# A change to a kernel

A Trainium2 kernel in Tile for eight cores. Each change is traced through the code before it is run; then its result is given, and at the end why.

## The inputs

From the reference program:

~~~python
D_MODEL = 2048
BATCH = 1
SEQ = 512
DEPTH = 2
CTX_LEN = 256
GRID_W = 64
D_MIX = D_MODEL
POOL_WIDTH = D_MIX // 4
POOL_WINDOWS = (2, 4, 8, 16)
POOL_GROUPS = 4
FNET_WIDTH = D_MIX // 4
FNET_HEADS = 4
MLA_HEADS = 8
QK_NOPE_DIM = 128
QK_ROPE_DIM = 64
QK_HEAD_DIM = QK_NOPE_DIM + QK_ROPE_DIM
V_HEAD_DIM = 128
MLA_WIDTH = MLA_HEADS * V_HEAD_DIM
Q_LORA_RANK = D_MODEL // 4
KV_LORA_RANK = D_MODEL // 4
N_FREQ_PER_AXIS = QK_ROPE_DIM // 4
ROPE_THETA = 10000.0
EPS = 1e-6
Q_BLOCK = 128
SM_SCALE = QK_HEAD_DIM ** -0.5
OFF_POOL = 0
OFF_POOL_GATE = OFF_POOL + POOL_WIDTH
OFF_FNET = OFF_POOL_GATE + POOL_WIDTH
OFF_FNET_GATE = OFF_FNET + FNET_WIDTH
OFF_CQ = OFF_FNET_GATE + FNET_WIDTH
OFF_CKV = OFF_CQ + Q_LORA_RANK
OFF_KROPE = OFF_CKV + KV_LORA_RANK
OFF_MLA_GATE = OFF_KROPE + QK_ROPE_DIM
D_IN = OFF_MLA_GATE + MLA_WIDTH
kernel_name = 'hybrid_pool_fnet_mla_diffusion_block'
_drawn_inputs = setup_float32
def setup_float32(seed: int = 0) -> dict:
    key = jax.random.key(0)
    ks = jax.random.split(key, 20)
    f32 = jnp.float32
    nrm = lambda k, shape, s: jax.random.normal(k, shape, f32) * s
    gpc = POOL_WIDTH // POOL_GROUPS
    gfc = FNET_WIDTH // FNET_HEADS
    return {
        'x': nrm(ks[0], (BATCH, SEQ, D_MODEL), 1.0),
        'c': nrm(ks[1], (BATCH, D_MODEL), 1.0),
        'ctx': nrm(ks[2], (BATCH, CTX_LEN, D_MODEL), 1.0),
        'c_ctx': nrm(ks[3], (D_MODEL,), 1.0),
        'norm_w': 1.0 + nrm(ks[4], (DEPTH, D_MODEL), 0.02),
        'w_ada': nrm(ks[5], (DEPTH, D_MODEL, 3 * D_MODEL), 0.5 * D_MODEL ** -0.5),
        'b_ada': nrm(ks[6], (DEPTH, 3 * D_MODEL), 0.02),
        'w_in': nrm(ks[7], (DEPTH, D_MODEL, D_IN), D_MODEL ** -0.5),
        'pool_w': nrm(ks[8], (DEPTH, POOL_GROUPS, gpc, gpc), gpc ** -0.5),
        'pool_scale': 1.0 + nrm(ks[9], (DEPTH, POOL_WIDTH), 0.1),
        'fnet_w': nrm(ks[10], (DEPTH, FNET_HEADS, gfc, gfc), gfc ** -0.5),
        'q_norm_w': 1.0 + nrm(ks[11], (DEPTH, Q_LORA_RANK), 0.02),
        'w_uq': nrm(ks[12], (DEPTH, Q_LORA_RANK, MLA_HEADS * QK_HEAD_DIM), Q_LORA_RANK ** -0.5),
        'kv_norm_w': 1.0 + nrm(ks[13], (DEPTH, KV_LORA_RANK), 0.02),
        'w_ukv': nrm(ks[14], (DEPTH, KV_LORA_RANK, MLA_HEADS * (QK_NOPE_DIM + V_HEAD_DIM)), KV_LORA_RANK ** -0.5),
        'q_head_norm_w': 1.0 + nrm(ks[15], (DEPTH, QK_HEAD_DIM), 0.02),
        'k_head_norm_w': 1.0 + nrm(ks[16], (DEPTH, QK_HEAD_DIM), 0.02),
        'w_out': nrm(ks[17], (DEPTH, D_MIX, D_MODEL), D_MIX ** -0.5),
    }
def setup_float32(seed=0):
    import zlib
    import numpy as np
    out = dict(_drawn_inputs(seed))
    spreads = {}
    factors = {'ctx': 8.0,
     'c_ctx': 3.013,
     'norm_w': 8.0,
     'b_ada': 4.193,
     'pool_scale': 4.31,
     'q_norm_w': 8.0,
     'w_uq': 4.451,
     'kv_norm_w': 8.0,
     'q_head_norm_w': 8.0,
     'k_head_norm_w': 8.0}
    for name, (base, spread) in spreads.items():
        noise = np.random.default_rng([zlib.crc32(name.encode()), seed]).standard_normal(out[name].shape)
        drawn = base * np.exp(spread * noise) if base else spread * noise
        out[name] = __import__('jax').numpy.asarray(drawn.astype(out[name].dtype))
    for name, factor in factors.items():
        out[name] = (out[name] * factor).astype(out[name].dtype)
    return out
def setup_inputs():
    return {k: jnp.asarray(v).astype(jnp.bfloat16) for k, v in setup_float32(0).items()}
~~~

## The kernel

This version passes the check below. Parts that the changes do not touch are left out, as marked.

~~~python
import math
import numpy as np
import concourse.bass as bass
from concourse import mybir
F32 = mybir.dt.float32
F16 = mybir.dt.float16
BF = mybir.dt.bfloat16
ACT = mybir.ActivationFunctionType
ALU = mybir.AluOpType
AX = mybir.AxisListType
ALLC = ("core_a", "core_b", "hbm")
QUAD = ("core_b", "hbm")
NX, NCTX, NT = 512, 256, 768
D = 2048
EPS = 1e-6
HS = 2.0 ** -8
# ... lines 17 to 37 left out
    for n, dst in ((512, big), (256, small)):
# ... lines 39 to 47 left out
        dst[4, 0] = np.cos(ang) / np.sqrt(n)
        dst[4, 1] = -np.sin(ang) / np.sqrt(n)
# ... lines 50 to 91 left out
def kernel(tc, ins, outs):
    nc = tc.nc
    tab = {k: nc.inline_tensor(v, name="tab_" + k) for k, v in _tables().items()}
    pid = nc.partition_id()
# ... lines 96 to 100 left out
    V, S, P = nc.vector, nc.scalar, nc.tensor
    SYNC = mybir.DependencyInfo(mybir.DependencyClass.Sync, mybir.DependencyReason.DATA)
    queue = []
    def after(a, b):
        tc.add_manual_dep(a.ins, b.ins.name, SYNC, reason="pace the loads")
    def ld(out, in_, paced=True, start=None):
        d = nc.sync.dma_start(out=out, in_=in_)
        if start is not None:
            after(d, start)
        if paced:
            if len(queue) >= 2:
                after(d, queue[-2])
            queue.append(d)
        return d
    with tc.sbuf_pool(name="const", bufs=1) as cp, \
            tc.sbuf_pool(name="wts", bufs=1) as wp, \
            tc.sbuf_pool(name="act", bufs=1) as ap, \
# ... lines 118 to 125 stand in the diff
            with tc.collective(replica_groups=GROUP, shared_outs=[dst], sems=1, stream=stream) as cc:
                (recv,) = cc.sems
                inc = cc.remote_dma_broadcast_einops(dst, src, remote_sem=recv, repeat=pat)
                cc.wait_inc(recv, inc, acquire=[dst])
        def const_col(v, name):
# ... lines 131 to 141 stand in the diff
        def ada_rows(dst, b, l):
            for d in range(2):
# ... lines 144 to 156 stand in the diff
            b = 13 * l
            S.dma_start(out=rows2[b:b + 4, :], in_=ins["q_norm_w"][l].rearrange("(d p) -> d p", p=128))
            S.dma_start(out=rows2[b + 4:b + 8, :], in_=ins["kv_norm_w"][l].rearrange("(d p) -> d p", p=128))
            S.dma_start(out=rows2[b + 8:b + 9, :], in_=ins["q_head_norm_w"][l:l + 1, 0:128])
            S.dma_start(out=rows2[b + 9:b + 10, :], in_=ins["k_head_norm_w"][l:l + 1, 0:128])
            S.dma_start(out=rows2[b + 10:b + 11, 0:64], in_=ins["q_head_norm_w"][l:l + 1, 128:192])
            S.dma_start(out=rows2[b + 11:b + 12, 0:64], in_=ins["k_head_norm_w"][l:l + 1, 128:192])
            S.dma_start(out=rows2[b + 12:b + 13, :], in_=ins["pool_scale"][l:l + 1, :])
        win = [wp.tile([128, 16, 640], BF, name="win0", tag="win"), None]
        PART = {"c": 0, "u": 128, "g": 256, "m": 384}
        def load_win(l, part, paced=True, start=None):
            t = win[l]
            src = ins["w_in"][l].rearrange("(k p) j -> p k j", p=128)
            off = {"c": pid * 128 + OFF_C, "u": off_u, "g": off_u + 512, "m": pid * 128 + OFF_MG}
            if part != "k":
                o = PART[part]
                ld(t[:, :, o:o + 128], src[:, :, bass.ds(off[part], 128)], paced, start)
            else:
                ld(t[:, :, 512:576], src[:, :, OFF_KR:OFF_KR + 64], paced, start)
                kr = t[:, :, 512:576].rearrange("p k (h b j) -> p k h b j", h=2, b=2)
                ro = t[:, :, 576:640].rearrange("p k (h b j) -> p k h b j", h=2, b=2)
                for h in range(2):
                    V.tensor_copy(out=ro[:, :, h, 0, :], in_=kr[:, :, h, 1, :])
                    V.tensor_copy(out=ro[:, :, h, 1, :], in_=kr[:, :, h, 0, :])
# ... lines 181 to 189 left out
        def load_wout(l):
            t = wp.tile([128, 16, 256], BF, name="wout", tag="wout")
            ld(t[:], ins["w_out"][l].rearrange("(k p) j -> p k j", p=128))
            return t
        load_win(0, "c", False)
        c_eps = const_col(EPS, "c_eps")
        c_lnh = const_col(math.log(1.0 / HS), "c_lnh")
        c_qeps = const_col(QS * QS * EPS * EPS, "c_qeps")
        c_lnq = const_col(math.log(192 ** -0.5), "c_lnq")
        c_lncs = const_col(math.log(CS), "c_lncs")
# ... lines 200 to 205 stand in the diff
        V.tensor_copy(out=ident_f[:], in_=ident[:])
        ps = bank(BF)
        P.transpose(ps[:, 0:32], rows[0:32, :], ident_bf[0:32, 0:32])
        ccol = cp.tile([128, 32], F32, name="ccol")
        V.tensor_copy(out=ccol[:], in_=ps[:, 0:32])
        sc = cp.tile([128, 16, 2], F16, name="sc")
        e32 = cp.tile([128, 32], F32, name="e32")
        V.tensor_scalar(out=e32[:], in0=ccol[:], scalar1=-44.0, scalar2=None, op0=ALU.max)
        S.activation(e32[:], e32[:], ACT.Exp, scale=-1.0)
        V.tensor_scalar(out=e32[:], in0=e32[:], scalar1=1.0, scalar2=None, op0=ALU.add)
        V.reciprocal(e32[:], e32[:])
        V.tensor_tensor(out=sc[:].rearrange("p k v -> p v k"),
                        in0=ccol[:].rearrange("p (v k) -> p v k", v=2),
                        in1=e32[:].rearrange("p (v k) -> p v k", v=2), op=ALU.mult)
        xT = ap.tile([128, 2, NT], BF, name="xT")
# ... lines 221 to 234 left out
        def ada(w, groups, modc, acols):
            ps = bank()
            for g in groups:
                for k in range(16):
                    P.matmul(ps[:, 2 * g:2 * g + 2], w[:, k, g * 128:(g + 1) * 128], sc[:, k, :],
                             start=(k == 0), stop=(k == 15))
# ... lines 241 to 252 stand in the diff
                                scalar2=acols[:, 6 + d:7 + d], op0=ALU.add, op1=ALU.mult)
            V.tensor_scalar(out=acol[:], in0=acol[:], scalar1=HS, scalar2=None, op0=ALU.mult)
        def gate_cols(modc, gcol):
# ... lines 256 to 282 stand in the diff
                P.matmul(ps[:, t * 128:(t + 1) * 128], col[:, t:t + 1].to_broadcast([128, 128]), ident_f[:],
                         start=True, stop=True)
            S.activation(dst, ps[:, 0:256], ACT.Ln, scale=scale, bias=c_eps)
            if bias is None:
# ... lines 287 to 312 stand in the diff
            P.transpose(ps[:, 0:26], rows2[0:26, :], ident_bf[0:26, 0:26])
            V.tensor_copy(out=cols[:], in_=ps[:, 0:26])
        def prep(l, uq, ukv, pw):
            b = 13 * l
            wq = wp.tile([128, 4, 256], F16, name="wq", tag="wq", bufs=2)
            wkv = wp.tile([128, 4, 256], F16, name="wkv", tag="wkv", bufs=2)
            for k in range(4):
                V.tensor_scalar(out=wkv[:, k, :], in0=ukv[:, k, :], scalar1=cols[:, b + 4 + k:b + 5 + k],
# ... lines 321 to 336 left out
            rq = wp.tile([128, 768], F16, name="ropeq", tag="ropeq", bufs=2)
            V.tensor_scalar(out=rq[:], in0=rope, scalar1=wr[:, 0:1], scalar2=None, op0=ALU.mult)
            rk = wp.tile([128, 96], F16, name="ropekw", tag="ropekw", bufs=2)
            V.tensor_scalar(out=rk[:], in0=ropek[:], scalar1=wr[:, 1:2], scalar2=KS, op0=ALU.mult, op1=ALU.mult)
            wkq = cp.tile([128, 1], F32, name=f"wkq{l}")
# ... lines 342 to 344 left out
            P.matmul(ps[:, 0:128], chan[:, 1, :], pwh[:, 1, :], start=False, stop=True)
            P.matmul(ps[:, 128:256], chan[:, 2, :], pwh[:, 1, :], start=True, stop=True)
            rm = wp.tile([128, 256], F16, name="rm", tag="rm", bufs=2)
            V.tensor_copy(out=rm[:], in_=ps[:, 0:256])
            scol = cp.tile([128, 1], F32, name=f"scol{l}")
            V.scalar_tensor_tensor(out=scol[:], in0=cols[:, b + 12:b + 13], scalar=mask[:, 0:1], in1=mask[:, 1:2],
                                   op0=ALU.mult, op1=ALU.add)
# ... lines 352 to 373 stand in the diff
            L.kn = ap.tile([128, NT], F16, name="kn", tag="kn")
            L.kr = ap.tile([64, NT], F16, name="kr", tag="kr")
            L.vt = ap.tile([128, 6, 128], F16, name="vt", tag="vt")
            L.mg = ap.tile([128, NT], F16, name="mg", tag="mg")
            L.gg = ap.tile([128, NT], F16, name="gg", tag="gg")
            L.KR = ap.tile([128, 8, 96], F16, name="KR", tag="KR")
            L.vv = ap.tile([128, 6, 256], F16, name="vv", tag="vv")
            L.CA = {}
            return L
        def bias_cols(L, part):
# ... lines 384 to 390 stand in the diff
            L.bias[part] = bc
        def project(L, part, chunks):
            o = PART[part]
            ps = bank()
# ... lines 395 to 408 stand in the diff
        def bcol(L, part, chunks):
            v = 1 if chunks[0] == 0 else 0
            return L.bias[part][:, v:v + 1]
        def latent_mm(L, i):
            return project(L, "c", [i])
# ... lines 414 to 433 stand in the diff
            ps = bank()
            for k in range(16):
                P.matmul(ps[:, 0:96], L.w[:, k, 512:640], HK[:, k, :], start=(k == 0), stop=(k == 15))
            bk = L.bias["k"]
            krp = tp.tile([128, 96], F32, name="krp")
            V.tensor_tensor(out=krp[:], in0=ps[:, 0:96], in1=rsk[:], op=ALU.mult)
            V.tensor_scalar(out=krp[:, 0:32], in0=krp[:, 0:32], scalar1=bk[:, 1:2], scalar2=None, op0=ALU.add)
# ... lines 441 to 446 left out
        def rotary_fold(L, krw, ks):
            ps = bank()
            P.matmul(ps[0:64, 0:96], fold, krw[:], start=True, stop=True)
            V.tensor_copy(out=ks[0:64, :], in_=ps[0:64, 0:96])
            exchange(L.KR[:], ks[:], "R p f -> S p R f", "kr")
        def mixer_in(L, chunks):
            ps = project(L, "u", chunks)
            t, n, o = scaled(L, ps, chunks)
            S.activation(L.uT[:, o:o + n], t[:, 0:n], ACT.Identity, bias=bcol(L, "u", chunks))
        def gate(L, part, chunks, g, cs):
# ... lines 457 to 463 stand in the diff
            if cs:
                S.activation(e[:, 0:n], e[:, 0:n], ACT.Exp, scale=-1.0, bias=c_lncs)
            else:
                S.activation(e[:, 0:n], e[:, 0:n], ACT.Exp, scale=-1.0)
            V.scalar_tensor_tensor(out=g[:, o:o + n], in0=t[:, 0:n], scalar=bc, in1=e[:, 0:n],
# ... lines 469 to 481 stand in the diff
            S.activation(skv[64:128, :].rearrange("p (r f) -> p r f", r=8), L.KR[64:128, :, 32 * i:32 * i + 32],
# ... lines 483 to 489 stand in the diff
            V.tensor_tensor(out=s1[:], in0=k1[:], in1=k1[:], op=ALU.mult)
            return k1, s1, skv
        def keys_norm(L, i, k1, s1, skv, wkq):
            pa = bank()
            P.matmul(pa[:, 0:256], ones_bf[:], s1[:], start=True, stop=False)
            P.matmul(pa[:, 0:256], ones_bf[64:128, :], skv[64:128, :], start=False, stop=True)
            rr = tp.tile([128, 256], F32, name="rr", bufs=2)
            S.activation(rr[:], pa[:, 0:256], ACT.Ln, scale=1.0 / 192, bias=c_eps)
            S.activation(rr[:], rr[:], ACT.Exp, scale=-0.5)
            V.scalar_tensor_tensor(out=L.kn[:, tok(i)], in0=k1[:], scalar=wkq[:, 0:1], in1=rr[:],
                                   op0=ALU.mult, op1=ALU.mult)
            V.scalar_tensor_tensor(out=L.kr[:, tok(i)].rearrange("p (r f) -> p r f", r=8),
                                   in0=L.KR[0:64, :, 32 * i:32 * i + 32], scalar=1.0 / KS,
                                   in1=rr[0:64, :].rearrange("p (r f) -> p r f", r=8), op0=ALU.mult, op1=ALU.mult)
        def values(L, i, wkv):
            ps = bank()
            for t in range(2):
                for k in range(4):
                    P.matmul(ps[:, t * 128:(t + 1) * 128], L.C[i][:, 4 + k, t * 128:(t + 1) * 128],
                             wkv[:, k, 128:256], start=(k == 0), stop=(k == 3))
            for t in range(2):
                S.activation(L.vt[:, 2 * i + t, :], ps[:, t * 128:(t + 1) * 128], ACT.Copy,
                             scale=L.zcol[i][:, t:t + 1])
        def queries(L, i, wq, rq):
# ... lines 514 to 520 stand in the diff
            S.activation(s1[:], ps[:, 0:256], ACT.Square)
            S.activation(s2[:], ps[0:64, 256:512], ACT.Square)
            qt = tp.tile([128, 256], F16, name="qt", bufs=2)
            V.tensor_tensor(out=qt[:], in0=ps[:, 256:512], in1=rq[:, tok(i)], op=ALU.mult)
            V.tensor_copy(out=L.qn[:, tok(i)], in_=ps[:, 0:256])
            return s1, s2, qt
        def queries_norm(L, i, s1, s2, qt):
            ps = bank()
            for t in range(2):
                P.matmul(ps[:, t:t + 1], s1[:, t * 128:(t + 1) * 128], ones_bf[:, 0:1], start=True, stop=False)
                P.matmul(ps[:, t:t + 1], s2[:, t * 128:(t + 1) * 128], ones_bf[0:64, 0:1], start=False, stop=True)
            pf = bank()
            P.matmul(pf[0:64, 0:256], fold, qt[:], start=True, stop=True)
            V.tensor_copy(out=L.qr[:, tok(i)], in_=pf[0:64, 0:256])
            qsc = cp.tile([128, 2], F32, name=f"qsc{L.l}{i}")
            V.scalar_tensor_tensor(out=qsc[:], in0=L.zq[i][:], scalar=192 * QS * QS * EPS / 512, in1=ps[:, 0:2],
                                   op0=ALU.mult, op1=ALU.add)
            S.activation(qsc[:], qsc[:], ACT.Ln, scale=1.0 / 192, bias=c_qeps)
# ... lines 539 to 565 stand in the diff
        def att_values(L, j, PT, nk):
            i, h = j // 2, j % 2
            ps = bank()
            for k in range(nk // 128):
                P.matmul(ps[:, 0:128], L.vt[:, k, :], PT[:, k * 128:(k + 1) * 128],
                         start=(k == 0), stop=(k == nk // 128 - 1))
            if h == 0:
                L.cm = tp.tile([128, 256], F16, name="cm", bufs=2)
            V.tensor_tensor(out=L.cm[:, h * 128:h * 128 + 128], in0=ps[:, 0:128],
                            in1=L.mg[:, j * 128:j * 128 + 128], op=ALU.mult)
            if h == 1:
                M = ap.tile([128, 8, 256], F16, name="CM", tag=f"C{i}")
# ... lines 578 to 597 stand in the diff
                P.matmul(ps[:, 0:256], L.uT[:, s * 128:(s + 1) * 128], rm[:], start=True, stop=True)
                S.activation(L.vv[:, s, :], ps[:, 0:256], ACT.Identity)
        def mix_tokens(L, seg, scol):
            lo, n = ((0, 256), (256, 512))[seg]
            ns = n // 128
            ps = bank()
# ... lines 604 to 623 left out
        def out_last(L, i, wo, xdst, o):
            v = 1 if i == 0 else 0
            gcol = mods[L.l][2]
            for d in range(2):
                ps = L.acc[d]
                for k in range(8):
                    P.matmul(ps[:, 0:256], wo[:, 8 + k, d * 128:(d + 1) * 128], L.CM[i][:, k, :],
# ... lines 631 to 653 stand in the diff
        ld(com[:], tab["com"][:])
        perm = com[0:64, 0:128]
        fold = com[:, 128:192]
        rope = com[:, 192:960]
        ropek = cp.tile([128, 96], F16, name="ropek")
        S.dma_start(out=ropek[:], in_=tab["ropek"][bass.ds(pid, 1)].rearrange("o p j -> p (o j)"))
        mask = cp.tile([128, 2], F32, name="mask")
        S.dma_start(out=mask[:], in_=tab["mask"][bass.ds(pid, 1)].rearrange("o p j -> p (o j)"))
        chan = cp.tile([128, 3, 128], F16, name="chan")
        S.dma_start(out=chan[:], in_=tab["chan"][bass.ds(pid, 1)].rearrange("o p a j -> p (o a) j"))
        row_loads(0)
        row_loads(1)
        mix0 = load_mix(0)
        load_win(0, "m")
        load_win(0, "g")
        lbig = cp.tile([128, 2, 4, 512], F16, name="lbig")
        lsm = cp.tile([128, 2, 2, 256], F16, name="lsm")
        for a in range(2):
            ld(lbig[:, a], tab["big"][bass.ds(var, 1), a].rearrange("o (t p) j -> p (o t) j", p=128))
            ld(lsm[:, a], tab["small"][bass.ds(var, 1), a].rearrange("o (t p) j -> p (o t) j", p=128))
        load_ada(0, wada0, 2)
# ... lines 675 to 717 stand in the diff
            gate(L, "m", chunks, L.mg, True)
        def g_gate(L, chunks):
# ... lines 720 to 731 stand in the diff
                load_ada(1, more["wada1"], g)
        def ada1(groups):
            if "acols1" not in more:
# ... lines 735 to 782 stand in the diff
            xo = tp.tile([128, 2, 256], BF, name="xo", bufs=2)
            out_last(B, i, wout1, xo, 0)
            ot = tp.tile([128, 2, 256], BF, name="ot", bufs=2)
            for t in range(2):
                ps = bank(BF)
                for d in range(2):
                    P.transpose(ps[:, d * 128:(d + 1) * 128], xo[:, d, t * 128:(t + 1) * 128], ident_bf[:])
# ... lines 790 to 794 left out
~~~

## The check

Each version is built for the chip and then run in the instruction-level simulator with its race detector on. The run must end, and the outputs must be finite and agree with the reference within bounds. A version can fail by a data race, a semaphore race, a deadlock, NaN or inf, wrong values, a read of memory that it has not written, or a refusal by the build. The simulator fills memory that was never written with NaN and refuses most reads of bytes that still belong to an earlier tile. Tile gives a tile its slot at its first write; tiles of one tag take their slots in the order in which the code first writes them, while other ready work may be reordered; a deadlock over slots is found when the kernel is built.

## Change 1, to the kernel above

~~~diff
--- before.py
+++ after.py
@@ -118,8 +118,7 @@
             tc.sbuf_pool(name="tmp", bufs=1) as tp, \
             tc.psum_pool(name="ps", bufs=4) as pp, \
             tc.psum_pool(name="psw", bufs=2) as pw2, \
-            tc.manual_schedule(engines={mybir.EngineType.PE}):
-        S.preload_act_table_set("natural_log_exp_and_others")
+            tc.manual_schedule(engines={mybir.EngineType.PE, mybir.EngineType.Activation, mybir.EngineType.DVE}):
         def bank(dt=F32):
             return pp.tile([128, 512 if dt == F32 else 1024], dt, name="bank", tag="bank")
         def exchange(dst, src, pat, stream):
@@ -131,11 +130,6 @@
             t = cp.tile([128, 1], F32, name=name)
             V.memset(t[:], v)
             return t[:, 0:1]
-        ident = cp.tile([128, 128], F16, name="ident")
-        ld(ident[:], tab["ident"][:], False)
-        x_sb = tp.tile([128, 6, 256], BF, name="x_sb", tag="e")
-        ld(x_sb[:, 0:2, :], ins["ctx"][0].rearrange("(t p) d -> p t d", p=128), False)
-        ld(x_sb[:, 2:6, :], ins["x"][0].rearrange("(t p) d -> p t d", p=128), False)
         rows = cp.tile([40, 128], BF, name="rows")
         S.dma_start(out=rows[0:16, :], in_=ins["c"].rearrange("b (k p) -> (b k) p", p=128))
         S.dma_start(out=rows[16:32, :], in_=ins["c_ctx"].rearrange("(k p) -> k p", p=128))
@@ -144,13 +138,19 @@
                 S.dma_start(out=dst[b + 3 * d:b + 3 * d + 3, :],
                             in_=ins["b_ada"][l].rearrange("(k x) -> k x", k=3)[:, bass.ds(pid * 256 + d * 128, 128)])
             S.dma_start(out=dst[b + 6:b + 8, :], in_=ins["norm_w"][l].rearrange("(d p) -> d p", p=128))
+        ident = cp.tile([128, 128], F16, name="ident")
+        ld(ident[:], tab["ident"][:], False)
+        x_sb = tp.tile([128, 6, 256], BF, name="x_sb", tag="e")
+        ld(x_sb[:, 0:2, :], ins["ctx"][0].rearrange("(t p) d -> p t d", p=128), False)
+        ld(x_sb[:, 2:6, :], ins["x"][0].rearrange("(t p) d -> p t d", p=128), False)
+        ada_rows(rows, 32, 0)
+        S.preload_act_table_set("natural_log_exp_and_others")
         def load_ada(l, t, g, paced=True, start=None):
             src = ins["w_ada"][l].rearrange("(k p) (g x) -> p k g x", p=128, g=3)
             ld(t[:, :, g * 256:(g + 1) * 256], src[:, :, g, bass.ds(pid * 256, 256)], paced, start)
         wada0 = wp.tile([128, 16, 768], BF, name="wada", tag="wada")
         load_ada(0, wada0, 1, False)
         load_ada(0, wada0, 0, False)
-        ada_rows(rows, 32, 0)
         rows2 = cp.tile([26, 128], BF, name="rows2")
         V.memset(rows2[:], 0.0)
         def row_loads(l):
@@ -200,6 +200,8 @@
         c_one = const_col(1.0, "c_one")
         ones_bf = cp.tile([128, 128], BF, name="ones_bf")
         V.memset(ones_bf[:], 1.0)
+        fill_bf = cp.tile([128, 512], BF, name="fill_bf")
+        V.memset(fill_bf[:], 0.0)
         ident_bf = cp.tile([128, 128], BF, name="ident_bf")
         V.tensor_copy(out=ident_bf[:], in_=ident[:])
         ident_f = cp.tile([128, 128], F32, name="ident_f")
@@ -241,12 +243,6 @@
             for g in groups:
                 V.tensor_scalar(out=modc[:, g, :], in0=ps[:, 2 * g:2 * g + 2], scalar1=acols[:, g:g + 1],
                                 scalar2=None, op0=ALU.add)
-        def send_shift(l):
-            shs = tp.tile([128, 4], F16, name="shs")
-            V.tensor_copy(out=shs[:], in_=mods[l][0][:, 0:2, :].rearrange("p d v -> p (d v)"))
-            SH = ap.tile([128, 8, 4], F16, name="SH", tag=f"SH{l}")
-            exchange(SH[:], shs[:], "R p f -> S p R f", "sh")
-            return SH
         def scale_cols(modc, acol, acols):
             for d in range(2):
                 V.tensor_scalar(out=acol[:, d, :], in0=modc[:, 2 + d, :], scalar1=1.0,
@@ -256,27 +252,35 @@
             V.tensor_scalar(out=gcol[:], in0=modc[:, 4:6, :], scalar1=1.0 / CS, scalar2=None, op0=ALU.mult)
         def tok(i):
             return slice(256 * i, 256 * i + 256)
-        def send_h(l, i, xsrc):
-            acol = mods[l][1]
-            v = 1 if i == 0 else 0
-            hs = tp.tile([128, 2, 256], F16, name="hs", bufs=2)
-            for d in range(2):
-                V.tensor_scalar(out=hs[:, d, :], in0=xsrc[:, d, tok(i)], scalar1=acol[:, d, v:v + 1],
-                                scalar2=None, op0=ALU.mult)
-            H = ap.tile([128, 8, 2, 256], F16, name="H", tag=f"H{i}")
-            exchange(H[:], hs[:], "R p d f -> S p R d f", f"h{i}")
-            return H
-        def token_sums(parts, i, name):
+        def token_sums(parts, dst):
             ps = bank()
             for t in range(2):
                 for j, sq in enumerate(parts):
                     P.matmul(ps[:, t:t + 1], sq[:, t * 128:(t + 1) * 128], ones_bf[:, 0:1],
                              start=(j == 0), stop=(j == len(parts) - 1))
-            own = tp.tile([128, 2], F32, name="own" + name, bufs=2)
-            V.tensor_copy(out=own[:], in_=ps[:, 0:2])
-            alls = ap.tile([128, 8, 2], F32, name="all" + name, tag=f"all{name}{i}")
-            exchange(alls[:], own[:], "R p f -> S p R f", f"s{name}{i}")
-            return alls
+            V.tensor_copy(out=dst, in_=ps[:, 0:2])
+        def h_squares(i, xsrc):
+            parts = []
+            for d in range(2):
+                sq = tp.tile([128, 256], BF, name=f"sqx{d}", bufs=2)
+                S.activation(sq[:], xsrc[:, d, tok(i)], ACT.Square)
+                parts.append(sq)
+            hs = tp.tile([128, 520], F16, name="hs", bufs=3)
+            token_sums(parts, hs[:, 512:516].bitcast(F32))
+            return hs
+        def h_send(l, i, xsrc, hs, shift):
+            modc, acol, _ = mods[l]
+            v = 1 if i == 0 else 0
+            for d in range(2):
+                V.tensor_scalar(out=hs[:, d * 256:d * 256 + 256], in0=xsrc[:, d, tok(i)],
+                                scalar1=acol[:, d, v:v + 1], scalar2=None, op0=ALU.mult)
+            if shift:
+                V.tensor_copy(out=hs[:, 516:520], in_=modc[:, 0:2, :].rearrange("p d v -> p (d v)"))
+            else:
+                V.memset(hs[:, 516:520], 0.0)
+            H = ap.tile([128, 8, 520], F16, name="H", tag=f"H{i}")
+            exchange(H[:], hs[:], "R p f -> S p R f", f"h{i}")
+            return H
         def spread(col, dst, scale, bias):
             ps = bank()
             for t in range(2):
@@ -287,26 +291,24 @@
                 S.activation(dst, dst, ACT.Exp, scale=-0.5)
             else:
                 S.activation(dst, dst, ACT.Exp, scale=-0.5, bias=bias)
-        def x_stats(i, xsrc):
-            parts = []
-            for d in range(2):
-                sq = tp.tile([128, 256], BF, name=f"sqx{d}", bufs=2)
-                S.activation(sq[:], xsrc[:, d, tok(i)], ACT.Square)
-                parts.append(sq)
-            return token_sums(parts, i, "x")
-        def make_rstd(alls, rstd, i):
+        def make_rstd(L, i):
             col = tp.tile([128, 2], F32, name="rcol", bufs=2)
-            V.tensor_reduce(out=col[:], in_=alls[:].rearrange("p r t -> p t r"), op=ALU.add, axis=AX.X)
-            spread(col, rstd[:, tok(i)], 1.0 / D, c_lnh)
+            V.tensor_reduce(out=col[:], in_=L.H[i][:, :, 512:516].bitcast(F32).rearrange("p r t -> p t r"),
+                            op=ALU.add, axis=AX.X)
+            spread(col, L.rstd[:, tok(i)], 1.0 / D, c_lnh)
+        def warm(ps, n):
+            for _ in range(n):
+                P.matmul(ps[:, 0:512], ones_bf[:], fill_bf[:], start=True, stop=True)
         mods = [(cp.tile([128, 6, 2], F32, name=f"modc{l}"), cp.tile([128, 2, 2], F32, name=f"acol{l}"),
                  cp.tile([128, 2, 2], F32, name=f"gcol{l}")) for l in range(2)]
+        hs0 = [h_squares(i, xT) for i in range(3)]
         acols0 = ada_cols(rows, 32, 0)
         ada(wada0, (2, 3), mods[0][0], acols0)
         scale_cols(mods[0][0], mods[0][1], acols0)
-        H0s = [send_h(0, i, xT) for i in range(3)]
+        H0s = [h_send(0, 0, xT, hs0[0], False)]
         ada(wada0, (0, 1), mods[0][0], acols0)
-        SH0 = send_shift(0)
-        allx0 = [x_stats(i, xT) for i in range(3)]
+        H0s.append(h_send(0, 1, xT, hs0[1], True))
+        H0s.append(h_send(0, 2, xT, hs0[2], False))
         cols = cp.tile([128, 26], F32, name="cols")
         def wide_cols():
             ps = bank(BF)
@@ -352,22 +354,20 @@
             return wq, wkv, rq, rk, wkq, rm, scol
         class Layer:
             pass
-        def start_layer(l, H, SH, xT):
+        def start_layer(l, H, shift, xT):
             L = Layer()
-            L.l, L.H, L.SH, L.xT = l, H, SH, xT
+            L.l, L.H, L.shift, L.xT = l, H, shift, xT
             L.full = l == 0
             L.w = win[l]
             L.b = 13 * l
             L.rstd = ap.tile([128, NT], F32, name="rstd", tag="rstd")
             L.bias = {}
             L.C = [None] * 3
-            L.allc = [None] * 3
             L.CM = [None] * 3
             L.qsc = [None] * 3
             L.zq = [None] * 3
             L.zcol = [None] * 3
             L.sbc = ap.tile([128, NT], F32, name="sbc", tag="sbc")
-            L.cs = ap.tile([128, NT], F16, name="cs", tag="cs")
             L.uT = ap.tile([128, NT], F16, name="uT", tag="uT")
             L.qn = ap.tile([128, NT], F16, name="qn", tag="qn")
             L.qr = ap.tile([64, NT], F16, name="qr", tag="qr")
@@ -384,7 +384,7 @@
             ps = bank()
             o = 512 if part == "k" else PART[part]
             for k in range(16):
-                P.matmul(ps[:, 0:2], L.w[:, k, o:o + 128], L.SH[:, k // 2, 2 * (k % 2):2 * (k % 2) + 2],
+                P.matmul(ps[:, 0:2], L.w[:, k, o:o + 128], L.H[L.shift][:, k // 2, 516 + 2 * (k % 2):518 + 2 * (k % 2)],
                          start=(k == 0), stop=(k == 15))
             bc = cp.tile([128, 2], F32, name=f"bc{part}{L.l}")
             V.tensor_copy(out=bc[:], in_=ps[:, 0:2])
@@ -395,14 +395,14 @@
             first = None
             for j, i in enumerate(chunks):
                 for k in range(16):
-                    m = P.matmul(ps[:, j * 256:j * 256 + 256], L.w[:, k, o:o + 128], L.H[i][:, k // 2, k % 2, :],
+                    m = P.matmul(ps[:, j * 256:j * 256 + 256], L.w[:, k, o:o + 128], L.H[i][:, k // 2, 256 * (k % 2):256 * (k % 2) + 256],
                                  start=(k == 0), stop=(k == 15))
                     first = first or m
             L.first = first
             return ps
         def scaled(L, ps, chunks):
             n = 256 * len(chunks)
-            t = tp.tile([128, 512], F32, name="t", bufs=3)
+            t = tp.tile([128, 512], F32, name="t", bufs=2)
             o = 256 * chunks[0]
             V.tensor_tensor(out=t[:, 0:n], in0=ps[:, 0:n], in1=L.rstd[:, o:o + n], op=ALU.mult)
             return t, n, o
@@ -414,20 +414,21 @@
         def latent_out(L, i, ps):
             t, n, o = scaled(L, ps, [i])
             bc = bcol(L, "c", [i])
-            S.activation(L.cs[:, tok(i)], t[:, 0:n], ACT.Identity, bias=bc)
-            C = ap.tile([128, 8, 256], F16, name="C", tag=f"C{i}")
-            exchange(C[:], L.cs[:, tok(i)], "R p f -> S p R f", f"c{i}")
-            L.C[i] = C
+            cs = tp.tile([128, 260], F16, name="cs", bufs=3)
             sq = tp.tile([128, 256], BF, name="sqc", bufs=2)
             S.activation(sq[:], t[:, 0:n], ACT.Square, bias=bc)
-            return sq
-        def latent_sums(L, i, sq):
-            L.allc[i] = token_sums([sq], i, "c")
+            S.activation(cs[:, 0:256], t[:, 0:n], ACT.Identity, bias=bc)
+            return cs, sq
+        def latent_send(L, i, cs, sq):
+            token_sums([sq], cs[:, 256:260].bitcast(F32))
+            C = ap.tile([128, 8, 260], F16, name="C", tag=f"C{i}")
+            exchange(C[:], cs[:], "R p f -> S p R f", f"c{i}")
+            L.C[i] = C
         def rotary(L, rk):
             HK = tp.tile([128, 16, 96], F16, name="HK", tag="e")
             for i in range(3):
-                V.tensor_copy(out=HK[:, :, 32 * i:32 * i + 32],
-                              in_=L.H[i][:].rearrange("p r d f -> p (r d) f")[:, :, bass.ds(pid * 32, 32)])
+                V.tensor_copy(out=HK[:, :, 32 * i:32 * i + 32].rearrange("p (r d) f -> p r d f", d=2),
+                              in_=L.H[i][:, :, 0:512].rearrange("p r (d f) -> p r d f", d=2)[:, :, :, bass.ds(pid * 32, 32)])
             rsk = tp.tile([128, 96], F32, name="rsk")
             for i in range(3):
                 V.tensor_copy(out=rsk[:, 32 * i:32 * i + 32], in_=L.rstd[:, bass.ds(pid * 32 + 256 * i, 32)])
@@ -457,7 +458,7 @@
             ps = project(L, part, chunks)
             t, n, o = scaled(L, ps, chunks)
             bc = bcol(L, part, chunks)
-            e = tp.tile([128, 512], F32, name="e", tag="e2", bufs=2)
+            e = tp.tile([128, 512], F32, name="e", tag="e2")
             V.tensor_scalar(out=e[:, 0:n], in0=t[:, 0:n], scalar1=bc, scalar2=-44.0, op0=ALU.add, op1=ALU.max)
             S.activation(e[:, 0:n], e[:, 0:n], ACT.Exp, scale=-1.0)
             S.activation(e[:, 0:n], e[:, 0:n], ACT.Ln, bias=c_one)
@@ -469,13 +470,13 @@
                                    op0=ALU.add, op1=ALU.mult)
         def latent_norms(L, i):
             zc = tp.tile([128, 2], F32, name="zc", bufs=2)
-            V.tensor_reduce(out=zc[:], in_=L.allc[i][:, 4:8, :].rearrange("p r t -> p t r"), op=ALU.add, axis=AX.X)
+            V.tensor_reduce(out=zc[:], in_=L.C[i][:, 4:8, 256:260].bitcast(F32).rearrange("p r t -> p t r"), op=ALU.add, axis=AX.X)
             spread(zc, L.sbc[:, tok(i)], 1.0 / 512, None)
             zcol = cp.tile([128, 2], F32, name=f"zcol{L.l}{i}")
             S.activation(zcol[:], zc[:], ACT.Ln, scale=1.0 / 512, bias=c_eps)
             S.activation(zcol[:], zcol[:], ACT.Exp, scale=-0.5)
             zq = cp.tile([128, 2], F32, name=f"zq{L.l}{i}")
-            V.tensor_reduce(out=zq[:], in_=L.allc[i][:, 0:4, :].rearrange("p r t -> p t r"), op=ALU.add, axis=AX.X)
+            V.tensor_reduce(out=zq[:], in_=L.C[i][:, 0:4, 256:260].bitcast(F32).rearrange("p r t -> p t r"), op=ALU.add, axis=AX.X)
             L.zcol[i], L.zq[i] = zcol, zq
         def keys(L, i, wkv, wkq):
             skv = tp.tile([128, 256], BF, name="skv", bufs=2)
@@ -483,7 +484,7 @@
                          ACT.Square)
             pk = bank()
             for k in range(4):
-                P.matmul(pk[:, 0:256], wkv[:, k, 0:128], L.C[i][:, 4 + k, :], start=(k == 0), stop=(k == 3))
+                P.matmul(pk[:, 0:256], wkv[:, k, 0:128], L.C[i][:, 4 + k, 0:256], start=(k == 0), stop=(k == 3))
             k1 = tp.tile([128, 256], F16, name="k1", bufs=3)
             V.tensor_tensor(out=k1[:], in0=pk[:, 0:256], in1=L.sbc[:, tok(i)], op=ALU.mult)
             s1 = tp.tile([128, 256], BF, name="s1", bufs=3)
@@ -514,7 +515,7 @@
             ps = bank()
             for h in range(2):
                 for k in range(4):
-                    P.matmul(ps[:, 256 * h:256 * h + 256], wq[:, k, 128 * h:128 * h + 128], L.C[i][:, k, :],
+                    P.matmul(ps[:, 256 * h:256 * h + 256], wq[:, k, 128 * h:128 * h + 128], L.C[i][:, k, 0:256],
                              start=(k == 0), stop=(k == 3))
             s1 = tp.tile([128, 256], BF, name="s1", bufs=3)
             s2 = tp.tile([64, 256], BF, name="s2", bufs=2)
@@ -539,27 +540,34 @@
             S.activation(qsc[:], qsc[:], ACT.Exp, scale=-0.5, bias=c_lnq)
             L.qsc[i] = qsc
         def att_scores(L, j):
-            i = j // 2
-            nk = 256 if i == 0 else 768
+            nk = 256 if j < 2 else 768
             q = slice(j * 128, j * 128 + 128)
             wt = pw2.tile([128, 1024], F32, name="wide", tag="wide")
             for o in range(0, nk, 512):
                 n = min(512, nk - o)
                 P.matmul(wt[:, o:o + n], L.qn[:, q], L.kn[:, o:o + n], start=True, stop=False)
                 P.matmul(wt[:, o:o + n], L.qr[:, q], L.kr[:, o:o + n], start=False, stop=True)
-            mx = tp.tile([128, 4], F32, name="mx", bufs=3)
+            return wt, nk
+        def att_max(L, j, wt, nk):
+            mx = tp.tile([128, 4], F32, name="mx", bufs=4)
             V.tensor_reduce(out=mx[:, 0:1], in_=wt[:, 0:nk], op=ALU.max, axis=AX.X)
-            sc = L.qsc[i][:, j % 2:j % 2 + 1]
+            sc = L.qsc[j // 2][:, j % 2:j % 2 + 1]
             V.tensor_scalar(out=mx[:, 1:2], in0=mx[:, 0:1], scalar1=sc, scalar2=-1.0, op0=ALU.mult, op1=ALU.mult)
-            pt = tp.tile([128, 768], F16, name="pt", bufs=2)
+            return mx
+        def att_exp(L, j, wt, nk, mx):
+            sc = L.qsc[j // 2][:, j % 2:j % 2 + 1]
+            pt = tp.tile([128, 768], F16, name="pt", bufs=3)
             S.activation(pt[:, 0:nk], wt[:, 0:nk], ACT.Exp, scale=sc, bias=mx[:, 1:2], accum_out=mx[:, 2:3])
+            return pt
+        def att_norm(pt, nk, mx):
             V.reciprocal(mx[:, 3:4], mx[:, 2:3])
             V.tensor_scalar(out=pt[:, 0:nk], in0=pt[:, 0:nk], scalar1=mx[:, 3:4], scalar2=None, op0=ALU.mult)
-            return pt, nk
-        def att_turn(L, j, pt, nk):
+        def att_turn(pt, nk):
             ps = bank(F16)
             for k in range(nk // 128):
                 P.transpose(ps[:, k * 128:(k + 1) * 128], pt[:, k * 128:(k + 1) * 128], ident[:])
+            return ps
+        def att_copy(ps, nk):
             PT = tp.tile([128, 768], F16, name="PT", bufs=2)
             S.activation(PT[:, 0:nk], ps[:, 0:nk], ACT.Copy)
             return PT
@@ -578,20 +586,35 @@
                 exchange(M[:], L.cm[:], "R p f -> S p R f", f"m{i}")
                 L.CM[i] = M
         def attention(L, tiles, fill):
-            st, tr = {}, {}
-            def filler():
-                if fill:
-                    fill.pop(0)()
             n = len(tiles)
-            for a in range(n + 2):
-                if a < n:
-                    st[a] = att_scores(L, tiles[a])
-                if 0 <= a - 1 < n:
-                    filler()
-                    tr[a - 1] = att_turn(L, tiles[a - 1], *st[a - 1])
-                if 0 <= a - 2 < n:
-                    filler()
-                    att_values(L, tiles[a - 2], tr[a - 2], st[a - 2][1])
+            wt, mx, pt, PT = {}, {}, {}, {}
+            def scores(a):
+                wt[a] = att_scores(L, tiles[a])
+            def top(a):
+                mx[a] = att_max(L, tiles[a], *wt[a])
+            def expo(a):
+                pt[a] = att_exp(L, tiles[a], *wt[a], mx[a])
+            for a in range(min(2, n)):
+                scores(a)
+                top(a)
+                expo(a)
+            for a in range(n):
+                nk = wt[a][1]
+                ahead = a + 2 < n
+                if ahead:
+                    scores(a + 2)
+                att_norm(pt[a], nk, mx[a])
+                ps = att_turn(pt[a], nk)
+                if ahead:
+                    top(a + 2)
+                PT[a] = att_copy(ps, nk)
+                if ahead:
+                    expo(a + 2)
+                for f in fill.get(a, ()):
+                    f()
+                if a:
+                    att_values(L, tiles[a - 1], PT[a - 1], wt[a - 1][1])
+            att_values(L, tiles[n - 1], PT[n - 1], wt[n - 1][1])
         def mix_channels(L, tiles, rm):
             for s in tiles:
                 ps = bank()
@@ -631,23 +654,28 @@
                              start=False, stop=(k == 7))
                 V.scalar_tensor_tensor(out=xdst[:, d, o:o + 256], in0=ps[:, 0:256], scalar=gcol[:, d, v:v + 1],
                                        in1=L.xT[:, d, tok(i)], op0=ALU.mult, op1=ALU.add)
-        def all_latents(L, between=None):
-            prev = None
+        def latents(L):
+            ps, st = {}, {}
             for i in range(3):
-                ps = latent_mm(L, i)
-                if between and i in between:
-                    between[i]()
-                make_rstd(L.allx[i], L.rstd, i)
-                sq = latent_out(L, i, ps)
-                if prev is not None:
-                    latent_sums(L, *prev)
-                prev = (i, sq)
-            return prev
-        A = start_layer(0, H0s, SH0, xT)
-        A.allx = allx0
-        bias_cols(A, "c")
-        ps0 = latent_mm(A, 0)
-        start = A.first
+                ps[i] = latent_mm(L, i)
+                if i == 0:
+                    first = L.first
+                    if L.shift == 0:
+                        bias_cols(L, "c")
+                make_rstd(L, i)
+                if i > 0:
+                    if i == 1 and L.shift == 1:
+                        bias_cols(L, "c")
+                        st[0] = latent_out(L, 0, ps[0])
+                    latent_send(L, i - 1, *st[i - 1])
+                if i > 0 or L.shift == 0:
+                    st[i] = latent_out(L, i, ps[i])
+            bias_cols(L, "k")
+            latent_send(L, 2, *st[2])
+            return first
+        A = start_layer(0, H0s, 1, xT)
+        warm(bank(), 20)
+        start = latents(A)
         load_win(0, "k", True, start)
         load_win(0, "u", True, start)
         com = cp.tile([128, 128 + 64 + 768], F16, name="com")
@@ -675,43 +703,6 @@
         wout0 = load_wout(0)
         rows3 = cp.tile([8, 128], BF, name="rows3")
         ada_rows(rows3, 0, 1)
-        make_rstd(A.allx[0], A.rstd, 0)
-        sq0 = latent_out(A, 0, ps0)
-        ps1 = latent_mm(A, 1)
-        make_rstd(A.allx[1], A.rstd, 1)
-        sq1 = latent_out(A, 1, ps1)
-        latent_sums(A, 0, sq0)
-        ps2 = latent_mm(A, 2)
-        make_rstd(A.allx[2], A.rstd, 2)
-        sq2 = latent_out(A, 2, ps2)
-        latent_sums(A, 1, sq1)
-        bias_cols(A, "k")
-        wide_cols()
-        latent_sums(A, 2, sq2)
-        prep0 = prep(0, *mix0)
-        wq, wkv, rq, rk, wkq, rm, scol = prep0
-        kk = rotary(A, rk)
-        bias_cols(A, "u")
-        mixer_in(A, [0])
-        rotary_fold(A, *kk)
-        mixer_in(A, [1, 2])
-        def kqv(L, pr, fill, qchunks):
-            wq, wkv, rq, rk, wkq, rm, scol = pr
-            def filler():
-                if fill:
-                    fill.pop(0)()
-            for i in range(3):
-                latent_norms(L, i)
-                a = keys(L, i, wkv, wkq)
-                values(L, i, wkv)
-                filler()
-                keys_norm(L, i, *a, wkq)
-            for i in qchunks:
-                a = queries(L, i, wq, rq)
-                filler()
-                queries_norm(L, i, *a)
-            while fill:
-                filler()
         def m_gate(L, chunks):
             if "m" not in L.bias:
                 bias_cols(L, "m")
@@ -720,12 +711,41 @@
             if "g" not in L.bias:
                 bias_cols(L, "g")
             gate(L, "g", chunks, L.gg, False)
-        kqv(A, prep0, [lambda: m_gate(A, [0]), lambda: m_gate(A, [1, 2]),
-                       lambda: (mix_channels(A, [0, 1], rm)),
-                       lambda: (mix_channels(A, [2, 3, 4, 5], rm)),
-                       lambda: g_gate(A, [0]), lambda: mix_tokens(A, 0, scol)], [0, 1, 2])
+        bias_cols(A, "u")
+        mixer_in(A, [0])
+        wide_cols()
+        prep0 = prep(0, *mix0)
+        wq, wkv, rq, rk, wkq, rm, scol = prep0
+        kk = rotary(A, rk)
+        mixer_in(A, [1, 2])
+        rotary_fold(A, *kk)
+        def kqv(L, pr, qchunks, f1, f2):
+            wq, wkv, rq, rk, wkq, rm, scol = pr
+            latent_norms(L, 0)
+            a0 = keys(L, 0, wkv, wkq)
+            latent_norms(L, 1)
+            a1 = keys(L, 1, wkv, wkq)
+            keys_norm(L, 0, *a0, wkq)
+            latent_norms(L, 2)
+            a2 = keys(L, 2, wkv, wkq)
+            keys_norm(L, 1, *a1, wkq)
+            values(L, 0, wkv)
+            values(L, 1, wkv)
+            keys_norm(L, 2, *a2, wkq)
+            values(L, 2, wkv)
+            qs = []
+            for n, i in enumerate(qchunks):
+                qs.append((i, queries(L, i, wq, rq)))
+                if n == 0:
+                    f1()
+                else:
+                    queries_norm(L, qs[n - 1][0], *qs[n - 1][1])
+            f2()
+            queries_norm(L, qs[-1][0], *qs[-1][1])
+        kqv(A, prep0, [0, 1, 2], lambda: m_gate(A, [0]), lambda: m_gate(A, [1, 2]))
         more = {}
         def next_ada():
+            ada(wada0, (4, 5), mods[0][0], acols0)
             gate_cols(mods[0][0], mods[0][2])
             more["wada1"] = wp.tile([128, 16, 768], BF, name="wada", tag="wada")
             for g in (1, 0, 2):
@@ -735,48 +755,42 @@
                 more["acols1"] = ada_cols(rows3, 0, 1)
             ada(more["wada1"], groups, mods[1][0], more["acols1"])
         def loads1():
+            ada1((2, 3))
+            ada1((0, 1))
+            ada1((4, 5))
             scale_cols(mods[1][0], mods[1][1], more["acols1"])
             gate_cols(mods[1][0], mods[1][2])
-            more["SH"] = send_shift(1)
             win[1] = wp.tile([128, 16, 640], BF, name="win1", tag="wada")
             load_win(1, "c")
             more["mix"] = load_mix(1)
             for part in "kumg":
                 load_win(1, part)
-        fill = [lambda: g_gate(A, [1, 2]),
-                lambda: mix_tokens(A, 1, scol),
-                lambda: (ada(wada0, (4, 5), mods[0][0], acols0), next_ada())]
-        attention(A, [0, 1, 2, 3, 4, 5], fill)
-        for f in fill:
-            f()
+        mix_channels(A, [0, 1], rm)
+        g_gate(A, [0])
+        next_ada()
+        attention(A, [0, 1, 2, 3, 4, 5], {
+            0: [lambda: mix_channels(A, [2, 3, 4, 5], rm)],
+            1: [lambda: mix_tokens(A, 0, scol), lambda: g_gate(A, [1, 2])],
+            2: [lambda: mix_tokens(A, 1, scol)],
+            4: [loads1]})
         x1 = ap.tile([128, 2, NT], F32, name="x1")
-        H1s, allx1 = [None] * 3, [None] * 3
+        H1s = []
         for i in range(3):
             out_first(A, i, wout0)
-            if i == 0:
-                ada1((2, 3))
-                ada1((0, 1))
-                ada1((4, 5))
-                loads1()
             out_last(A, i, wout0, x1, 256 * i)
-            allx1[i] = x_stats(i, x1)
-            H1s[i] = send_h(1, i, x1)
+            hs = h_squares(i, x1)
+            H1s.append(h_send(1, i, x1, hs, i == 0))
         wout1 = load_wout(1)
-        B = start_layer(1, H1s, more["SH"], x1)
-        B.allx = allx1
-        bias_cols(B, "c")
+        B = start_layer(1, H1s, 0, x1)
         prep1 = prep(1, *more["mix"])
         wq, wkv, rq, rk, wkq, rm, scol = prep1
-        last = all_latents(B)
-        bias_cols(B, "k")
-        latent_sums(B, *last)
+        latents(B)
         kk = rotary(B, rk)
         bias_cols(B, "u")
         mixer_in(B, [1, 2])
         rotary_fold(B, *kk)
-        kqv(B, prep1, [lambda: m_gate(B, [1, 2]), lambda: mix_channels(B, [2, 3, 4, 5], rm),
-                       lambda: g_gate(B, [1, 2]), lambda: mix_tokens(B, 1, scol)], [1, 2])
-        attention(B, [2, 3, 4, 5], [])
+        kqv(B, prep1, [1, 2], lambda: m_gate(B, [1, 2]), lambda: mix_channels(B, [2, 3, 4, 5], rm))
+        attention(B, [2, 3, 4, 5], {0: [lambda: g_gate(B, [1, 2])], 1: [lambda: mix_tokens(B, 1, scol)]})
         dst = outs[0][0].rearrange("(t p) (r c) -> p r t c", p=128, r=8)
         for i in (1, 2):
             out_first(B, i, wout1)
~~~

### Trace

1. The hunks in order.
 - `manual_schedule` gains Activation and DVE; the preload of the activation table moves down.
 - `ident` and `x_sb` move below `rows`; `ada_rows(rows, 32, 0)` moves up.
 - New `fill_bf` [128,512] BF with a memset.
 - `send_shift`, `send_h` and `x_stats` go; `h_squares` and `h_send` build `hs` [128,520] F16 (bufs 3) and `H` [128,8,520].
 - `token_sums` writes a given destination; `make_rstd` reads `L.H[i][:, :, 512:516]`; new `warm`.
 - `bias_cols` reads the shift from `L.H[L.shift]`; `project` uses 256-wide slices of H; `t` falls to 2 buffers.
 - `latent_out` and `latent_send` build `cs` [128,260] and `C` [128,8,260]; `rotary`, `latent_norms`, `keys` and `queries` follow; tag `e2` falls to one buffer.
 - Attention is split into scores, max, exp, norm, turn, copy; `mx` 4, `pt` 3.
 - `all_latents` becomes `latents`, called for A and B; `kqv`, the fill table and the tail are reordered.

2. Packing. `hs[:, 512:516].bitcast(F32)` begins at byte 1024 and covers two fp32 values, bytes 1024 to 1031; 516:520 covers the four shift values. The row is 1040 bytes, and in H a peer's row begins at 1040·r, a multiple of 4. The Trainium skill's SBUF page asks only that an operand start at a multiple of its element size, which holds. `cs[:, 256:260]` sits at byte 512 of a 520-byte row, also a multiple of 4.

3. Is every byte of `hs` written before the exchange? 0:512 come from the two `tensor_scalar` trips, 512:516 from `token_sums`, and 516:520 from either `tensor_copy` or `V.memset(hs[:, 516:520], 0.0)`. For layer 0, chunk 0 gets zeros, and chunk 1 gets the shift after `ada(wada0, (0, 1), ...)`. `A = start_layer(0, H0s, 1, xT)` names chunk 1, and `B` names chunk 0, whose call has `i == 0` as its shift. Both agree with the sender, so this closes.

4. Shift index: at k = 0 it reads 516:518 of peer 0, at k = 7 it reads 518:520 of peer 3, at k = 15 it reads 518:520 of peer 7. The copy laid out `p (d v)`, so d = 1 is at 518. Correct.

5. Do in-order ACT and DVE together with PE deadlock over slots? In `attention`, with n = 6: the wide slots hold tiles 0 and 1; at a = 0, `scores(2)` needs tile 0 free, and its last reader `expo(0)` was written earlier. `pt[3]`, at a = 1, needs `pt[0]`, read last by `att_turn` at a = 0. `PT[2]` needs `PT[0]`, read by `att_values` at a = 1. `mx[4]`, at a = 2, needs `mx[0]`, finished in `att_norm` at a = 0. Each release precedes its claim in program order.

6. Banks in `latents(A)`: at i = 1 live tiles are `ps[0]`, `ps[1]`, then a `spread` bank, then the bias bank: four at most, the spread one being released by its Ln read. `latent_out(L, 0, ps[0])` then frees `ps[0]` before the token-sum bank is claimed. At i = 2, `ps[1]` has been consumed by `latent_out` at the end of trip 1. No cycle here.

7. `hs` with 3 buffers: the three layer-0 tiles are written by `hs0` before any send. The layer-1 tiles need the earlier exchanges finished, which were issued long before. `cs` with 3 buffers follows the same pattern per layer. `t` with 2: each `scaled` result is consumed before the second following one is claimed. Closed.

8. `latents(A)` against the loads. Which columns of `win0` are written when it runs? Printed beforehand is only `load_win(0, "c", False)`, which fills `t[:, :, 0:128]`. After the loop over i, `latents` runs `bias_cols(L, "k")`. There `o = 512 if part == "k"`, and for k = 0..15 the matmul takes `L.w[:, k, o:o + 128]`, that is columns 512:640 of `win0`, as stationary operand.

9. Who writes 512:640? `load_win(0, "k", True, start)` loads 512:576, and its DVE copies make 576:640. That call stands after `start = latents(A)`; it even takes `start` from the value `latents` returns. So in program order the sixteen reads come first, and the later write can be tied to them only as write after read. Could an unseen earlier load supply the bytes? The only printed call for part "k" of layer 0 is the later one, which would be redundant otherwise, and none of the printed writes of `win0` before it touches 512:640.

10. Was it the same in the earlier code? There `bias_cols(A, "k")` stood after the loads and after `latent_sums(A, 1, sq1)`, hence after the k load was traced. The change moved the read inside `latents` and left the load behind it. For layer B the order is right: `load_win(1, part)` for "kumg" is in `loads1`, before `latents(B)`.

11. Does scheduling rescue it? PE is under manual order, and dependencies follow the order of tracing; a read traced before the write gets no edge from it. `win0` is a `bufs=1` tile whose bytes there have no prior writer, so the matmul reads memory never written. `bc` for "k" comes from that read; `rotary` adds `bk[:, 1:2]` to `krp`, which feeds the rotary keys.

12. Remaining places. `warm(bank(), 20)` writes one full bank of 512 fp32 from `ones_bf` and `fill_bf`, both memset earlier; legal. `next_ada` reads `wada0` before claiming the `wada` slot for `wada1`, and `loads1` reads `wada1` in all three `ada1` calls before `win1` takes the slot. `M` [128,8,256] shares tag `C{i}` with the larger C, and a tag takes the maximum size. `rm` and `scol` are bound before the fills run.

13. Forecast. The packing, slots and bank order hold. The read of `win0` columns 512:640 in layer A before anything writes them is certain on every schedule, and comes early. It should be met as a read of never-written memory; NaN in the rotary keys is what it would spread as.

Verdict before the run: it reads memory that it has not written, or goes out of bounds (chance of passing: 4 in 100).

### Result

The version produced NaN or inf.

~~~text
concourse.bass_interp.WorkerFailure: Worker process crashed during simulation: 1 (exit code 1), 4 (exit code 1)
Worker 1 raised bass_rust.NonfiniteError: hs_198 has 9 nan elements, 0.013521634615384616%
(The other workers' errors are in this exception's `raised`, and on stderr.)
~~~

## Trying a fix

Worker 1 reports 9 NaN elements in `hs_198`; 9 of 128·520 = 66560 is the printed 0.0135%, so the whole F16 `hs` tile was read, as `exchange(H[:], hs[:], ...)` does. `h_squares` stores two fp32 sums in 512:516. The low half of an fp32 is arbitrary bits: about one in 32 has an all-ones F16 exponent, about 8 of 256 halves per tile. The change's bitcast packing set this off; `cs` and `C` repeat it. A repair must move the same bytes under a type where both kinds are finite: a finite F16 upper half cannot fill the fp32 exponent. Hence F32 tiles with F16 views, leaving `exchange` untouched. Steps 8 to 11 also hold: `bias_cols(L, "k")` precedes layer A's k load and moves behind it.

~~~diff
--- before.py
+++ after.py
@@ -266,20 +266,21 @@
                 S.activation(sq[:], xsrc[:, d, tok(i)], ACT.Square)
                 parts.append(sq)
-            hs = tp.tile([128, 520], F16, name="hs", bufs=3)
-            token_sums(parts, hs[:, 512:516].bitcast(F32))
+            hs = tp.tile([128, 260], F32, name="hs", bufs=3)
+            token_sums(parts, hs[:, 256:258])
             return hs
         def h_send(l, i, xsrc, hs, shift):
             modc, acol, _ = mods[l]
+            hv = hs[:].bitcast(F16)
             v = 1 if i == 0 else 0
             for d in range(2):
-                V.tensor_scalar(out=hs[:, d * 256:d * 256 + 256], in0=xsrc[:, d, tok(i)],
+                V.tensor_scalar(out=hv[:, d * 256:d * 256 + 256], in0=xsrc[:, d, tok(i)],
                                 scalar1=acol[:, d, v:v + 1], scalar2=None, op0=ALU.mult)
             if shift:
-                V.tensor_copy(out=hs[:, 516:520], in_=modc[:, 0:2, :].rearrange("p d v -> p (d v)"))
+                V.tensor_copy(out=hv[:, 516:520], in_=modc[:, 0:2, :].rearrange("p d v -> p (d v)"))
             else:
-                V.memset(hs[:, 516:520], 0.0)
-            H = ap.tile([128, 8, 520], F16, name="H", tag=f"H{i}")
+                V.memset(hv[:, 516:520], 0.0)
+            H = ap.tile([128, 8, 260], F32, name="H", tag=f"H{i}")
             exchange(H[:], hs[:], "R p f -> S p R f", f"h{i}")
-            return H
+            return H[:].bitcast(F16)
         def spread(col, dst, scale, bias):
             ps = bank()
@@ -415,14 +416,14 @@
             t, n, o = scaled(L, ps, [i])
             bc = bcol(L, "c", [i])
-            cs = tp.tile([128, 260], F16, name="cs", bufs=3)
+            cs = tp.tile([128, 130], F32, name="cs", bufs=3)
             sq = tp.tile([128, 256], BF, name="sqc", bufs=2)
             S.activation(sq[:], t[:, 0:n], ACT.Square, bias=bc)
-            S.activation(cs[:, 0:256], t[:, 0:n], ACT.Identity, bias=bc)
+            S.activation(cs[:, 0:128].bitcast(F16), t[:, 0:n], ACT.Identity, bias=bc)
             return cs, sq
         def latent_send(L, i, cs, sq):
-            token_sums([sq], cs[:, 256:260].bitcast(F32))
-            C = ap.tile([128, 8, 260], F16, name="C", tag=f"C{i}")
+            token_sums([sq], cs[:, 128:130])
+            C = ap.tile([128, 8, 130], F32, name="C", tag=f"C{i}")
             exchange(C[:], cs[:], "R p f -> S p R f", f"c{i}")
-            L.C[i] = C
+            L.C[i] = C[:].bitcast(F16)
         def rotary(L, rk):
             HK = tp.tile([128, 16, 96], F16, name="HK", tag="e")
@@ -671,5 +672,4 @@
                 if i > 0 or L.shift == 0:
                     st[i] = latent_out(L, i, ps[i])
-            bias_cols(L, "k")
             latent_send(L, 2, *st[2])
             return first
@@ -712,4 +712,5 @@
                 bias_cols(L, "g")
             gate(L, "g", chunks, L.gg, False)
+        bias_cols(A, "k")
         bias_cols(A, "u")
         mixer_in(A, [0])
@@ -786,4 +787,5 @@
         wq, wkv, rq, rk, wkq, rm, scol = prep1
         latents(B)
+        bias_cols(B, "k")
         kk = rotary(B, rk)
         bias_cols(B, "u")
~~~

Every row keeps its 1040 or 520 bytes, now sent as 260 or 130 fp32 words, all finite; the shift, data and sum offsets seen through the F16 views are unchanged. The k bias now follows the k load in both layers. New risks: the F32 to F16 bitcast, a second bitcast on that view, and slot or bank order under three manual engines, which the early stop never exercised. No space is added. The balance favours a pass. Chance of passing: 72 in 100.

The patched version passed the check.

The pass confirms that the exchanges run clean as F32. For the sums the patch only quiets the check, since the bytes sent stay the same; a chip run was not made. Moving the k bias cures a read before its load in layer A, untested alone; in layer B, where the load was already traced first, the move was not needed. The try's "A repair must move the same bytes" is too strict: the sums could also travel apart in F32 tiles, as before the change. The forecast's "which the early stop never exercised" is false for slots: a deadlock over slots is found when the kernel is built.

## Why change 1 failed

The message names the tile, and in the printed code only the exchange reads its sum columns as F16. The rule read from both is that an element of an exchanged tile that is nonfinite in the dtype in which the exchange reads it stops the run. Before the change the sums travelled in the F32 tiles `own` and `alls`, apart from the F16 data. For `win0` the rule is that a read traced before its write gets no edge from it; the k load used to be traced first.

On a chip this exchange is a same-dtype copy, which the Trainium skill's DMA page describes as memcpy, so only the checker objects.

The trace in hindsight. The forecast was wrong about what stops the run. Step 2 decided it: it tested only alignment and did not ask which dtype the exchange reads. Step 13 is false in "It should be met as a read of never-written memory"; the run stopped with NonfiniteError on an `hs` tile. Its "The packing, slots and bank order hold" is false for the packing.

The fault of steps 8 to 11 is real in the printed order, but was likely not reached, since the read itself would have been met before any layer-1 `hs`. The patched version does not have it: `bias_cols(A, "k")` stands after `load_win(0, "k", True, start)`. Its pass does not show the fault by itself, since both mends ran together, and step 9 only inferred that no left-out line loads part "k" of layer 0 earlier. The failing version got as far as the simulator, so the build found no deadlock over slots, and both results agree with the slot and bank claims of steps 5 to 7.

To carry over. When a change packs fp32 values by bitcast into a 16-bit float tile, check which dtype each later read of the whole tile uses, exchanges included, since the simulator may judge the raw halves as floats.
